# A change to a kernel

A Trainium2 kernel in Tile. Each change is traced through the code before it is run; then its result is given, and at the end why.

## The inputs

From the reference program:

~~~python
D_MODEL = 2048
BATCH = 1
SEQ = 512
DEPTH = 1
DEC_BATCH = 8
DEC_SEQ = 16
PAST_LEN = 512
CHUNK = 64
QBLOCK = 128
HEAD_DIM = 128
SB_HEADS = 6
BAND_HEADS = 6
MEM_HEADS = 4
SB_WIDTH = SB_HEADS * HEAD_DIM
BAND_WIDTH = BAND_HEADS * HEAD_DIM
MEM_WIDTH = MEM_HEADS * HEAD_DIM
N_MEM = 256
BAND_LEFT_CHUNKS = 8
BAND_ROWS = BAND_LEFT_CHUNKS * CHUNK
MAX_REL = 256
IN_WIDTH = 4 * SB_WIDTH + 4 * BAND_WIDTH + 2 * MEM_WIDTH + 3 * D_MODEL
RMS_EPS = 1e-6
NEG_INF = -1e30
kernel_name = "sandwich_gated_stickbreak_chunkband_stream_step"
_drawn_inputs = setup_inputs
def setup_inputs(seed: int = 0) -> dict:
    key = jax.random.key(seed)
    ks = jax.random.split(key, 24)
    nrm = lambda k, shape, scale: jax.random.normal(k, shape, jnp.float32) * scale
    band_rows = min(BAND_ROWS, PAST_LEN)
    return {
        'x_prompt': nrm(ks[0], (BATCH, SEQ, D_MODEL), 1.0),
        'x_sample': nrm(ks[1], (DEC_BATCH, DEC_SEQ, D_MODEL), 1.0),
        'cache_sb_k': nrm(ks[2], (DEPTH, DEC_BATCH, PAST_LEN, SB_HEADS, HEAD_DIM), 1.0),
        'cache_sb_v': nrm(ks[3], (DEPTH, DEC_BATCH, PAST_LEN, SB_HEADS, HEAD_DIM), 1.0),
        'cache_band_k': nrm(ks[4], (DEPTH, DEC_BATCH, band_rows, BAND_HEADS, HEAD_DIM), 1.0),
        'cache_band_v': nrm(ks[5], (DEPTH, DEC_BATCH, band_rows, BAND_HEADS, HEAD_DIM), 1.0),
        'cache_mem_k': nrm(ks[6], (DEPTH, DEC_BATCH, N_MEM, MEM_HEADS, HEAD_DIM), 1.0),
        'cache_mem_v': nrm(ks[7], (DEPTH, DEC_BATCH, N_MEM, MEM_HEADS, HEAD_DIM), 1.0),
        'mem_prompt': nrm(ks[8], (BATCH, N_MEM, D_MODEL), 1.0),
        'g_pre': 1.0 + nrm(ks[9], (DEPTH, D_MODEL), 0.02),
        'w_in': nrm(ks[10], (DEPTH, D_MODEL, IN_WIDTH), D_MODEL ** -0.5),
        'rel_bias': nrm(ks[11], (DEPTH, BAND_HEADS, 2 * MAX_REL + 1), 0.1),
        'g_mem': 1.0 + nrm(ks[12], (DEPTH, D_MODEL), 0.02),
        'w_mem_kv': nrm(ks[13], (DEPTH, D_MODEL, 2 * MEM_WIDTH), D_MODEL ** -0.5),
        'w_up_sb': nrm(ks[14], (DEPTH, SB_WIDTH, D_MODEL), SB_WIDTH ** -0.5),
        'w_up_band': nrm(ks[15], (DEPTH, BAND_WIDTH, D_MODEL), BAND_WIDTH ** -0.5),
        'w_up_mem': nrm(ks[16], (DEPTH, MEM_WIDTH, D_MODEL), MEM_WIDTH ** -0.5),
        'w_out': nrm(ks[17], (DEPTH, D_MODEL, D_MODEL), D_MODEL ** -0.5),
        'g_post': 1.0 + nrm(ks[18], (DEPTH, D_MODEL), 0.02),
    }
def setup_inputs(seed=0):
    import zlib
    import numpy as np
    out = dict(_drawn_inputs(seed))
    spreads = {}
    factors = {'rel_bias': 4.855, 'g_mem': 2.902, 'g_post': 4.021}
    for name, (base, spread) in spreads.items():
        noise = np.random.default_rng([zlib.crc32(name.encode()), seed]).standard_normal(out[name].shape)
        drawn = base * np.exp(spread * noise) if base else spread * noise
        out[name] = __import__('jax').numpy.asarray(drawn.astype(out[name].dtype))
    for name, factor in factors.items():
        out[name] = (out[name] * factor).astype(out[name].dtype)
    return out
~~~

## The kernel

This version passes the check below. Parts that the changes do not touch are left out, as marked.

~~~python
from contextlib import ExitStack
import concourse.bass as bass
import concourse.tile as tile
from concourse import mybir
from concourse.masks import make_identity
from concourse._compat import with_exitstack
F32 = mybir.dt.float32
F32R = mybir.dt.float32r
AF = mybir.ActivationFunctionType
ALU = mybir.AluOpType
AX = mybir.AxisListType
PSUM = bass.MemoryType.PSUM
DRAM = bass.MemoryType.DRAM
P = 128
D = 2048
KB = D // P
KH = KB // 2
TP = 512
NB = 8
TS = 16
NT = TP + NB * TS
HF = NT // 2
PAST = 512
NMEM = 256
REL = 256
EXT = 656
EPS = 1e-6
NEG = -1e30
SCALE = 128.0 ** -0.5
B = dict(wr=3, wh=4, wl=4, kc=2, kt=4, vc=8, b=2, e=2, raw=1, q=1, k=1, v=1, wt=1)
BESIDE = 24
PACE = 8
FIRST = 4
ORDER = (0, 6, 1, 12, 2, 7, 3, 13, 4, 8, 5, 14, 9, 15, 10, 11)
C_SB, C_BD, C_MM, C_GATE = 0, 3072, 6144, 7168
# ... lines 36 to 43 left out
):
    nc = tc.nc
    PE, ACT, DVE, POOL, SP = nc.tensor, nc.scalar, nc.vector, nc.gpsimd, nc.sync
    KQ = SP
    x_p = x_prompt[0]
    x_s = x_sample.rearrange("b t d -> (b t) d")
    w_in, w_kv, w_o = w_in[0], w_mem_kv[0], w_out[0]
    pw = ctx.enter_context(tc.tile_pool(name="pw", bufs=2))
    const = ctx.enter_context(tc.tile_pool(name="const", bufs=1))
    xs = ExitStack()
    xpool = xs.enter_context(tc.tile_pool(name="xpool", bufs=1, side="right", reuse_waits="tile"))
    dpool = ctx.enter_context(tc.tile_pool(name="dpool", bufs=1, space=DRAM))
    ident = const.tile([P, P], F32, name="ident")
    make_identity(nc, ident)
    msb = const.tile([P, P], F32, name="msb")
    nsb = const.tile([P, P], F32, name="nsb")
    mbd = const.tile([P, P], F32, name="mbd")
    xq = [[None, None], [None, None]]
    for i, j in ((0, 0), (0, 1), (1, 0), (1, 1)):
        xq[i][j] = tuple(xpool.tile([P, KH, HF], F32R, name=f"x{n}{i}{j}") for n in "hl")
    rext_d = dpool.tile([6, EXT], F32, name="rext_d")
    kv_d = dpool.tile([NMEM, 1024], F32, name="kv_d")
    st_d = [dpool.tile([P, TS + 512], F32, name=f"st_d{h}") for h in range(6)]
    keys_d = [dpool.tile([P, NB, (NMEM if i >= 12 else PAST)], F32, name=f"keys_d{i}") for i in range(16)]
    osg_d = [dpool.tile([P, NT], F32, name=f"osg_d{i}") for i in range(16)]
    b12_d = dpool.tile([P, KH, HF], F32, name="b12_d")
    raw_d = [[dpool.tile([P, NT], F32, name=f"raw_d{n}_{h}") if n in (0, 3) or n == 1 and h < 12 else None for h in range(16)]
             for n in range(4)]
    nat_d = [[dpool.tile([NT, P], F32, name=f"nat_d{n}_{h}") for h in range(12)] for n in range(2)]
    sig_d = [dpool.tile([P, NT], F32, name=f"sig_d{i}") for i in range(3 * KB)]
    def ext_ap(h, off, dims):
        t = rext_d[h:h + 1, off:off + 1]
        return bass.AP(tensor=t.tensor, offset=t.offset, ap=dims)
    def rows_of(prompt, sample, t):
        return prompt[t * P:(t + 1) * P] if t < 4 else sample
    def by_stream(ap):
        return ap.rearrange("p (a j i) -> p j a i", a=2, i=TS)
    def by_group(ap):
        return ap.rearrange("p (j a i) -> p j a i", a=2, i=TS)
    def split(hi, lo, src):
        ACT.copy(hi, src)
        DVE.tensor_tensor(lo, src, hi.bitcast(F32), op=ALU.subtract)
    class Slab:
        def __init__(self, tiles, step):
            self.tiles, self.step = tiles, step
        def __getitem__(self, at):
            return self.tiles[at[1] // self.step][:, at[1] % self.step]
    def parts_of(srcs, pool=None, bufs=None):
        hs, ls = [], []
        for src in srcs:
            shape = list(src.shape)
            wh = (pool or pw).tile(shape, F32R, tag="wh", name="wh", bufs=bufs or B["wh"])
            wl = (pool or pw).tile(shape, F32R, tag="wl", name="wl", bufs=bufs or B["wl"])
            split(wh, wl, src)
            hs.append(wh)
            ls.append(wl)
        step = srcs[0].shape[1]
        return Slab(hs, step), Slab(ls, step)
    def load_w(src, shape, pool=None, bufs=None):
        raw = pw.tile(shape, F32, tag="wr", name="wr", bufs=B["wr"])
        SP.dma_start(raw, src)
        step = 512 // shape[2]
        return parts_of([raw[:, k:min(k + step, shape[1])] for k in range(0, shape[1], step)], pool, bufs)
    def rms_scale(ss, pool, tag):
        t = pool.tile([P, 4], F32, tag=tag, name=tag)
        v, s, r, q = (t[:, i:i + 1] for i in range(4))
        DVE.tensor_scalar(v, ss, 1.0 / D, EPS, op0=ALU.mult, op1=ALU.add)
        ACT.activation(s, v, AF.Sqrt)
        DVE.reciprocal(r, s)
        DVE.tensor_tensor(q, r, r, op=ALU.mult)
        DVE.tensor_tensor(q, q, v, op=ALU.mult)
        DVE.tensor_scalar(q, q, -0.5, 1.5, op0=ALU.mult, op1=ALU.add)
        DVE.tensor_tensor(r, r, q, op=ALU.mult)
        return r
    def last_on(engine):
        return next(i for i in reversed(nc.cur_bb.bb.instructions) if i.engine == engine.engine)
    last_mm, back = None, False
    psx = ExitStack()
    ps_acc = psx.enter_context(tc.tile_pool(name="ps_acc", bufs=2, space=PSUM))
    ps_a = psx.enter_context(tc.tile_pool(name="ps_a", bufs=4, space=PSUM))
    def bank(name, own=False):
        return ps_a.tile([P, 512], F32, tag="ps" if own else "pa", name=name, bufs=1 if own else 3)
    def mm3(out, ah, al, bh, bl, start, stop):
        PE.matmul(out, ah, bh, start=start, stop=False)
        PE.matmul(out, ah, bl, start=False, stop=False)
        PE.matmul(out, al, bh, start=False, stop=stop)
# ... lines 130 to 143 left out
    def proj(*args):
        for _ in proj_steps(*args):
            pass
    def x_proj_steps(col, acc):
        nonlocal last_mm, back
        steps, back = proj_steps(w_in, col, KB, x_src, acc, 8, back), False
        for _ in range(KB // 4):
            with tc.issue_after(last_mm or last_on(PE)):
                next(steps)
            last_mm = last_on(PE)
            yield
    def x_src(k):
        h, l = ([xq[k // KH][j][n][:, k % KH] for j in range(2)] for n in range(2))
        return h, l
    def new_acc():
        return ps_acc.tile([P, 2, 512], F32, tag="acc", name="acc")
    def halves(t):
        return t.rearrange("p (s n) -> p s n", s=2)
    with ExitStack() as m0:
        pm = m0.enter_context(tc.tile_pool(name="pm", bufs=1))
        rb = pm.tile([6, 2 * REL + 1], F32, name="rb")
        rext = pm.tile([6, EXT], F32, name="rext")
        def sumsq(xr):
            junk = pm.tile([P, D], F32, tag="junk", name="junk")
            ss = pm.tile([P, 1], F32, tag="ss", name="ss", bufs=2)
            ACT.activation(junk, xr, AF.Square, accum_out=ss)
            return ss
        def raw_rows():
            return pm.tile([P, D], F32, tag="xr", name="xr", bufs=4)
        gm = pm.tile([KB, P], F32, name="gm")
        SP.dma_start(gm, g_mem.rearrange("l (k p) -> (l k) p", p=P))
        grow = pm.tile([1, D], F32, name="grow")
        SP.dma_start(grow, g_pre[0:1, :])
        ones = pm.tile([1, P], F32, name="ones")
        POOL.memset(ones, 1.0)
        mem = [raw_rows() for _ in range(2)]
        def load_mem(q):
            for t in range(2):
                SP.dma_start(mem[t][:, q * 512:(q + 1) * 512], mem_prompt[0, t * P:(t + 1) * P, q * 512:(q + 1) * 512])
# ... lines 183 to 185 left out
        gT = pm.tile([P, KB], F32, name="gT")
        DVE.tensor_copy(gT, tp[:, :KB])
        mh = pm.tile([P, KB, NMEM], F32R, name="mh")
        ml = pm.tile([P, KB, NMEM], F32R, name="ml")
        def mem_blocks(k0):
            tp = bank("tp", k0 % 8 == 6).rearrange("p (k n) -> p k n", k=2)
            for kk in range(2):
                k = k0 + kk
                for t in range(2):
                    PE.transpose(tp[:, kk, t * P:(t + 1) * P], mem[t][:, k * P:(k + 1) * P], ident)
                g = gT[:, k:k + 1]
                ACT.activation(mh[:, k], tp[:, kk], AF.Copy, scale=g)
                DVE.scalar_tensor_tensor(ml[:, k], tp[:, kk], g, mh[:, k].bitcast(F32),
                                         op0=ALU.mult, op1=ALU.subtract)
        mtmp = pm.tile([P, P], F32, tag="junk", name="mtmp")
        POOL.memset(mtmp, 1.0)
        POOL.affine_select(mtmp, mtmp, pattern=[[-TS, NB], [-1, TS]], compare_op=ALU.is_gt,
                           fill=0.0, base=0, channel_multiplier=1)
        POOL.affine_select(mtmp, mtmp, pattern=[[TS, NB], [0, TS]], compare_op=ALU.is_ge,
                           fill=0.0, base=TS - 1, channel_multiplier=-1)
# ... lines 206 to 208 left out
        ntmp = pm.tile([P, P], F32, tag="junk", name="ntmp")
# ... lines 210 to 215 left out
        gbx = pm.tile([P, D], F32, name="gbx")
        mr = []
        def mem_rms():
            for t in range(2):
                mr.append(rms_scale(sumsq(mem[t]), pm, f"rsm{t}"))
        xrs = []
        def load_x(t):
            xrs.append(raw_rows())
            SP.dma_start(xrs[t], rows_of(x_p, x_s, t))
# ... lines 225 to 239 left out
        def load_bias():
            SP.dma_start(rb, rel_bias[0])
            DVE.tensor_copy(rext[:, 0:384], rb[:, 129:513])
            DVE.tensor_copy(rext[:, 384:EXT], rb[:, 512:513].to_broadcast([6, EXT - 384]))
            POOL.dma_start(rext_d, rext)
            for h in range(6):
                POOL.dma_start(st_d[h].rearrange("(b t) n -> b t n", t=TS),
                               ext_ap(h, 112, [[0, NB], [1, TS], [1, TS + 512]]))
        extra = {}
        def spread_g():
            for n in range(4):
                t = bank("gb", n == 3)
                PE.matmul(t, ones, grow[:, n * 512:(n + 1) * 512], start=True, stop=True)
                ACT.copy(gbx[:, n * 512:(n + 1) * 512], t)
        for at, f in (*((0, lambda q=q: load_mem(q)) for q in range(1, 4)), (2, spread_g),
                      *((at, lambda t=t: load_x(t)) for t, at in enumerate((4, 5, 7, 8, 9))), (6, mem_rms),
                      *((at, lambda t=t: norm_x(t)) for t, at in enumerate((5, 6, 8, 9, 10))), (15, load_bias)):
            extra.setdefault(at, []).append(f)
        for cb in range(2):
# ... lines 259 to 271 left out
            kv = pm.tile([P, 2, 512], F32, tag="kv", name="kv")
# ... lines 273 to 276 left out
    stg = ctx.enter_context(tc.tile_pool(name="stg", bufs=3))
    def zero_padded(nkb):
        qm = pa.tile([P, 4, 64], F32, name=f"qm{nkb}")
        wTm = pa.tile([P, nkb, 4, 64], F32, name="wTm")
        for t in (qm, wTm):
            POOL.memset(t, 0.0)
        return qm, wTm
    def masked(t, lead):
        ap = t[:, 0, 0, 0:TS] if lead else t[:, 0, 0:TS]
        part = list(ap.ap[0])
        n = (lead or 1) * 4
        return bass.AP(tensor=ap.tensor, offset=ap.offset, ap=[part, [64, n], [48, 2], [1, TS]])
    def ins_of(x):
        return x.ins if hasattr(x, "ins") else x
    def interleave(*gens):
        gens = list(gens)
        while gens:
            for g in list(gens):
                try:
                    next(g)
                except StopIteration:
                    gens.remove(g)
    def loaded(n, h):
        t = pa.tile([P, NT], F32, tag=f"l{n}", name=f"l{n}")
        SP.dma_start(t, raw_d[n][h])
        return t
    def head_g(h):
        sg = pa.tile([P, NT], F32, tag="sg", name="sg", bufs=2)
        SP.dma_start(sg, raw_d[3][h])
        return sg
    def split_q(t, need_new=True):
        qh = pa.tile([P, TP], F32R, tag="qh", name="qh")
        ql = pa.tile([P, TP], F32R, tag="ql", name="ql")
        split(qh, ql, t[:, :TP])
        qr = None
        if need_new:
            qr = pa.tile([P, P], F32, tag="qr", name="qr")
            ACT.copy(by_group(qr), by_stream(t[:, TP:]))
        DVE.tensor_copy(masked(qm, 0), by_stream(t[:, TP:]))
        return qh, ql, qr
    def split_v(nat):
        vh = pa.tile([P, 4, P], F32R, tag="vh", name="vh")
        vl = pa.tile([P, 4, P], F32R, tag="vl", name="vl")
        n = nat.shape[1]
        split(vh[:, :n], vl[:, :n], nat)
        return vh, vl
    def w_tiles():
        return (pa.tile([P, 1024], F32R, tag="wth", name="wth", bufs=B["wt"]), pa.tile([P, 1024], F32R, tag="wtl", name="wtl", bufs=B["wt"]))
    def causal_prompt(q, k, v, sg, kind, strip):
        qh, ql, kh, kl, vh, vl = *q, *k, *v
        def weights(qb):
# ... lines 328 to 332 left out
            b = pa.tile([P, NT], F32, tag="b", name="b", bufs=B["b"])
            if kind == "sb":
                e = pa.tile([P, NT], F32, tag="e", name="e", bufs=B["e"])
# ... lines 336 to 346 left out
        def tiles(pair):
            w = [t.rearrange("p (k n) -> p k n", n=256) for t in w_tiles()]
            for t in w:
                POOL.memset(t[:, 2 * pair + 1, 0:P].bitcast(F32), 0.0)
            return w
        def turn(w, qb, b):
            tp = bank("tp")
            for kb in range(qb + 1):
                PE.transpose(tp[:, kb * P:(kb + 1) * P], b[:, kb * P:(kb + 1) * P], ident)
            c = slice(qb % 2 * P, (qb % 2 + 1) * P)
            split(w[0][:, :qb + 1, c], w[1][:, :qb + 1, c], tp[:, :(qb + 1) * P].rearrange("p (k n) -> p k n", n=P))
        def values(w, pair):
            o = bank("o")
            nkb = 2 * pair + 2
            for kb in range(nkb):
                mm3(o[:, :256], vh[:, kb], vl[:, kb], w[0][:, kb], w[1][:, kb], kb == 0, kb == nkb - 1)
            c = slice(pair * 256, pair * 256 + 256)
            DVE.tensor_tensor(sg[:, c], o[:, :256], sg[:, c], op=ALU.mult)
# ... lines 365 to 382 left out
    def stick(b, e, n):
        DVE.tensor_tensor_scan(e[:, 0:n][:, ::-1], e[:, 0:n][:, ::-1], e[:, 0:n][:, ::-1], 1.0,
                               op0=ALU.mult, op1=ALU.bypass)
        DVE.tensor_tensor(b[:, 0:n - 1], b[:, 0:n - 1], e[:, 1:n], op=ALU.mult)
    def softmax(p, s, scale=1.0):
        t = pa.tile([P, 3], F32, tag="sm", name="sm", bufs=4)
        DVE.tensor_reduce(t[:, 0:1], s, op=ALU.max, axis=AX.X, negate=True)
        if scale != 1.0:
            DVE.tensor_scalar(t[:, 0:1], t[:, 0:1], scale, None, op0=ALU.mult)
        ACT.activation(p, s, AF.Exp, bias=t[:, 0:1], scale=scale, accum_out=t[:, 1:2])
        DVE.reciprocal(t[:, 2:3], t[:, 1:2])
        DVE.tensor_scalar(p, p, t[:, 2:3], None, op0=ALU.mult)
    def mem_prompt_att(q, k, v, sg):
        qh, ql, kh, kl, vh, vl = *q, *k, *v
        wth, wtl = (t.rearrange("p (k n) -> p k n", n=512) for t in w_tiles())
        def turn(qb, b):
            tp = bank("tp")
            for kb in range(2):
                PE.transpose(tp[:, kb * P:(kb + 1) * P], b[:, kb * P:(kb + 1) * P], ident)
            c = slice(qb * P, (qb + 1) * P)
            split(wth[:, :, c], wtl[:, :, c], tp[:, :NMEM].rearrange("p (k n) -> p k n", n=P))
        for qb in range(4):
# ... lines 405 to 409 left out
            b = pa.tile([P, NT], F32, tag="b", name="b", bufs=B["b"])[:, :NMEM]
# ... lines 411 to 418 left out
    def sample_score(ck, qr, kr, kind, strips, left):
        nc_ = ck.shape[2]
        new = kind != "mm"
        def load_k(b):
            t = pa.tile([P, 32, 32], F32, tag="kc", name="kc", bufs=B["kc"])[:, :2 * nc_ // 32]
            t = t.rearrange("p c i -> p (c i)")
            SP.dma_start(t.rearrange("p (b n) -> p b n", b=2), ck[:, b:b + 2])
            return t
        s = bank("s", True)
        for par in range(2):
            kts = []
            for j in range(0, 4, 2):
                kc = load_k(4 * par + j)
                for h in range(2):
                    kt = pa.tile([P, TP], F32, tag="kt", name="kt", bufs=B["kt"])[:, :nc_]
# ... lines 434 to 436 left out
            def score(j):
                return PE.matmul(s[32 * j:32 * j + 32, :nc_], qm[:, j, par * 32:par * 32 + 32], kts[j],
                                 start=par == 0, stop=par == 1, tile_position=(0, 32 * j))
# ... lines 440 to 443 left out
        at = "b" if kind == "sb" else "e"
        b = pa.tile([P, NT], F32, tag=at, name=at, bufs=B[at])[:, :NT if new else nc_]
# ... lines 446 to 448 left out
        if kind == "sb":
            e = pa.tile([P, NT], F32, tag="e", name="e", bufs=B["e"])
# ... lines 451 to 463 left out
    def sample_out(cv, vn, sg, left, head):
# ... lines 465 to 468 left out
        for b_ in range(NB):
            t = pa.tile([P, 4, P], F32, tag="vc", name="vc", bufs=B["vc"])[:, :nkb]
# ... lines 471 to 477 left out
        if new:
            t2 = bank("t2")
            PE.transpose(t2[:, :P], b[:, TP:], ident)
            wn = pa.tile([P, P], F32, tag="wn", name="wn")
# ... lines 482 to 495 left out
        on = pa.tile([P, P], F32, tag="on", name="on")
# ... lines 497 to 503 left out
    def tokens(t):
        return t.rearrange("l b t h e -> (l b t) h e")
    def causal_head(i):
        kind, h = ("sb", i) if i < 6 else ("bd", i - 6)
        cv = (cache_sb_v, cache_band_v)[i // 6]
        kp, vp, ks, vs = (tokens(t)[:, h] for t in ((sbk_p, sbv_p, sbk_s, sbv_s), (bdk_p, bdv_p, bdk_s, bdv_s))[i // 6])
        strip, strips = None, None
        if kind == "bd":
            strip = pa.tile([P, 512], F32, tag="strip", name="strip")
            SP.dma_start(strip, ext_ap(h, 0, [[1, P], [1, 512]]))
            st = pa.tile([P, TS + 512], F32, tag="st1", name="st1")
            SP.dma_start(st, st_d[h])
            st2 = pa.tile([P, P], F32, tag="st2", name="st2")
# ... lines 517 to 522 left out
        nat = pa.tile([P, 4, P], F32, tag="nat", name="nat")
        SP.dma_start(nat, nat_d[1][i][:TP].rearrange("(t p) e -> p t e", p=P))
        POOL.dma_start(vp.rearrange("(t p) e -> p t e", p=P), nat)
        vn = pa.tile([P, P], F32, tag="vn", name="vn", bufs=2)
# ... lines 527 to 531 left out
        kh = pa.tile([P, TP], F32R, tag="kh", name="kh")
        kl = pa.tile([P, TP], F32R, tag="kl", name="kl")
# ... lines 534 to 536 left out
        kn = pa.tile([P, P], F32, tag="knT", name="knT")
# ... lines 538 to 542 left out
    def mem_head(h):
        vn = pa.tile([P, 4, P], F32, tag="nat", name="vnm")[:, :2]
        kn = pa.tile([P, NT], F32, tag="l2", name="knm")[:, :NMEM].rearrange("p (t e) -> p t e", t=2)
# ... lines 546 to 552 left out
        qh, ql, _ = split_q(qt, False)
        kh = pa.tile([P, TP], F32R, tag="kh", name="kh")[:, :NMEM]
        kl = pa.tile([P, TP], F32R, tag="kl", name="kl")[:, :NMEM]
# ... lines 556 to 562 left out
    tpool = gs.enter_context(tc.tile_pool(name="tpool", bufs=1, reuse_waits="tile"))
    def operand(n, pool):
        return tuple(pool.tile([P, KH, HF], F32R, name=f"t{c}{n}") for c in "hl")
    def put_sig(i, sig, queue=ACT):
        queue.dma_start(sig_d[i], sig)
    def gate_steps(i, queue=ACT):
        acc = new_acc()
        yield from x_proj_steps(C_GATE + i * P, acc)
        sig = stg.tile([P, NT], F32, tag="sig", name="sig")
        ACT.activation(halves(sig), acc[:, :, :HF], AF.Sigmoid)
        put_sig(i, sig, queue)
    t2, t1 = operand(2, tpool), operand(1, tpool)
    tpool2 = gs.enter_context(tc.tile_pool(name="tpool2", bufs=1, reuse_waits="tile"))
    t3, t4 = b12, operand(4, tpool2)
    sw = gs.enter_context(tc.tile_pool(name="sw", bufs=1, reuse_waits="tile"))
    def staged(slab):
        if slab:
            return sw.tile([P, 2, HF], F32, tag="wr2", name="r3", bufs=B["wr"])
        return sw.tile([P, 2, HF], F32, tag="rx", name="rx")
    def sums(k):
        r2, r1, r4 = (sw.tile([P, 2, HF], F32, tag="ws", name="rs", bufs=3) for _ in range(3))
        r3 = staged(k < 6)
        ks = slice(k, k + 2)
        for eng, t, q in ((POOL, r4, b21), (DVE, r1, b11), (DVE, r3, b12), (DVE, r2, b22)):
            eng.tensor_tensor(t, q[0][:, ks].bitcast(F32), q[1][:, ks].bitcast(F32), op=ALU.add)
        POOL.dma_start(b12_d[:, ks], r3)
        for t, x, y in ((r1, r3, r1), (r3, r2, r3), (r2, r2, r1), (r4, r4, r2)):
            DVE.tensor_tensor(t, x, y, op=ALU.subtract)
        for t, r in ((t1, r1), (t2, r2), (t4, r4)):
            split(t[0][:, ks], t[1][:, ks], r)
        return lambda: split(t3[0][:, ks], t3[1][:, ks], r3)
    third = []
    for i in range(FIRST):
        for _ in gate_steps(i):
            pass
        third.append(sums(2 * i))
    def load_quads(col, places=(0, 1, 0, 1)):
        raws = []
        for h in range(2):
            for c in range(2):
                pool, n = ((pw, "wr"), (sw, "wr2"))[places[2 * h + c]]
                t = pool.tile([P, 4, 2 * P], F32, tag=n, name=n, bufs=B["wr"])
                r = (h * KH + c * 4) * P
                SP.dma_start(t, w_in[r:r + 4 * P, col:col + 2 * P].rearrange("(k p) c -> p k c", p=P))
                raws.append(t)
        return [[[raws[2 * h + c][:, :, b * P:(b + 1) * P] for c in range(2)] for h in range(2)] for b in range(2)]
    def pieces(t):
        return [t[:, 4 * c:4 * c + 4] for c in range(2)]
    def block_pair(col, put, first=False, last=False):
        (a11, a12), (a21, a22) = load_quads(col, (0, 0, 0, 1) if first else (0, 1, 0, 1))
        def comb(eng, a, b, op):
            t = sw.tile([P, KH, P], F32, tag="ws", name="ws", bufs=3)
            for c, o in enumerate(pieces(t)):
                eng.tensor_tensor(o, a[c], b[c], op=op)
            return pieces(t)
        def product(bank_, w, x, first):
            wh, wl = parts_of(w)
            for k in range(KH):
                for n, (a, b) in enumerate(((wh, x[0]), (wh, x[1]), (wl, x[0]))):
                    PE.matmul(bank_, a[:, k], b[:, k], start=first and k == 0 and n == 0, stop=k == KH - 1 and n == 2,
                              skip_group_check=not first)
        def half(own=False):
            return bank("q", own)[:, :HF]
        o0, o1 = (stg.tile([P, NT], F32, tag="sig", name="sig") for _ in range(2))
        lo, hi = slice(0, HF), slice(HF, NT)
        def add(t, q):
            DVE.tensor_tensor(t, t, q, op=ALU.add)
# ... lines 630 to 666 left out
    def put_gate(i):
        def put(n, t, q):
            if q is None:
                ACT.activation(t, t, AF.Sigmoid)
            else:
                ACT.activation(t[:, HF:], t[:, HF:], AF.Sigmoid)
                ACT.activation(t[:, :HF], q, AF.Sigmoid)
            put_sig(i + n, t)
        return put
    def put_raw(n, h):
        def put(b, t, q):
            if q is not None:
                ACT.copy(t[:, :HF], q)
            if n == 3:
                u = sw.tile([P, NT], F32, tag="sl", name="sl")
# ... lines 682 to 684 left out
            if n in (1, 2):
                u = sw.tile([P, NT], F32, tag="sl", name="nl")
# ... lines 687 to 693 left out
    def cut_keys(i, b0, n):
        src, h = ((cache_sb_k, i), (cache_band_k, i - 6), (cache_mem_k, i - 12))[min(i // 6, 2)]
        for a in range(4):
            SP.dma_start(keys_d[i][32 * a:32 * a + 32, b0:b0 + n].rearrange("j b (c i) -> j (b c) i", i=32),
                         src[0, b0:b0 + n, :, h, 32 * a:32 * a + 32].rearrange("b (c j) i -> j (b c) i", j=32))
    gates = [*range(KB), *range(2 * KB, 3 * KB), *range(KB, 2 * KB)]
    pairs = [(c + 768 * n + h * P, put_raw(n, i + h)) for c, i in ((C_BD, 6), (C_SB, 0)) for n in range(4) for h in range(0, 6, 2)]
    pairs += [(C_MM + 512 * n + h * P, put_raw(3 * n, 12 + h)) for n in range(2) for h in range(0, 4, 2)]
    pairs += [(C_GATE + i * P, put_gate(i)) for i in gates[FIRST:-BESIDE:2]]
    cuts = [(i, b, 2) for i in ORDER for b in range(0, NB, 2)]
    for n, (col, put) in enumerate(pairs):
        block_pair(col, put, n == 0, n == len(pairs) - 1)
        with tc.issue_after(last_on(SP)):
            for _ in range(2):
                if n and cuts:
# ... lines 709 to 711 left out
    br = ExitStack()
    branches = ((w_up_sb, 6, 0, 0), (w_up_mem, 4, 12, 2 * KB), (w_up_band, 6, 6, KB))
    def fill_steps(done):
        for i in gates[-BESIDE:]:
            yield from gate_steps(i, POOL)
        xs.close()
        pm = ctx.enter_context(tc.tile_pool(name="mraw", bufs=1, side="right", reuse_waits="tile"))
        merged = pm.tile([P, KB, NT], F32, name="merged")
        po = br.enter_context(tc.tile_pool(name="osgp", bufs=6, side="right", reuse_waits="tile"))
        def load_o(i):
            r = po.tile([P, NT], F32, tag="sig", name="or", bufs=4)
            SP.dma_start(r, osg_d[i])
            hh = po.tile([P, NT], F32R, tag="oh", name="oh")
            ll = po.tile([P, NT], F32R, tag="ol", name="ol")
            split(hh, ll, r)
            return hh, ll
        for n, (w_up, nh, i0, g0) in enumerate(branches):
            while not done.issuperset(range(i0, i0 + nh)):
                yield
            parts = [load_o(i0 + h) for h in range(nh)]
            def o_src(k):
                return [[t[:, j * HF:(j + 1) * HF] for j in range(2)] for t in parts[k]]
            for j in (k + i for k in range(KH) for i in (0, KH)):
                yield from up_steps(w_up, nh, o_src, j, n, merged[:, j], g0, po)
        up_done.append(merged)
    def up_steps(w_up, nh, src, j, n, m, g0, po):
        nonlocal last_mm
        acc = new_acc()
        steps = proj_steps(w_up[0], j * P, nh, src, acc)
        for _ in range((nh + 3) // 4):
            with tc.issue_after(last_mm):
                next(steps)
            last_mm = last_on(PE)
            yield
        sig = po.tile([P, NT], F32, tag="sig", name="sig", bufs=4)
        SP.dma_start(sig, sig_d[g0 + j])
        if n == 0:
            DVE.tensor_tensor(halves(m), acc[:, :, :HF], halves(sig), op=ALU.mult)
        else:
            DVE.tensor_tensor(halves(sig), acc[:, :, :HF], halves(sig), op=ALU.mult)
            POOL.tensor_tensor(m, m, sig, op=ALU.add)
    up_done = []
    with tc.tile_pool(name="att", bufs=1, reuse_waits="tile") as pa:
# ... lines 755 to 757 left out
        def fill(n=1):
            for _ in range(n):
                next(filler, None)
        for n, h in enumerate(ORDER):
            with tc.issue_after(last_mm or last_on(PE)):
                prompt, score, out = causal_head(h) if h < 12 else mem_head(h - 12)
            fill()
            parts_, due = [rest, prompt, score], 0
            while parts_:
                for g in list(parts_):
                    with tc.issue_after(last_mm or last_on(PE)):
                        if next(g, parts_) is parts_:
                            parts_.remove(g)
# ... lines 771 to 776 left out
        for _ in rest:
            pass
        done.add(ORDER[-1])
        for _ in filler:
            pass
    merged = up_done[0]
    (a11, a21), (a12, a22) = ([merged[:, k * KH:(k + 1) * KH, t * 256:(t + 1) * 256] for t in range(2)] for k in range(2))
# ... lines 784 to 786 left out
    pg = ctx.enter_context(tc.tile_pool(name="pg", bufs=1, reuse_waits="tile"))
    t1s = ctx.enter_context(tc.tile_pool(name="pt1", bufs=1, reuse_waits="tile"))
    t0s = ExitStack()
    t0p = t0s.enter_context(tc.tile_pool(name="pt0", bufs=1, reuse_waits="tile"))
    py = ctx.enter_context(tc.tile_pool(name="py", bufs=1, side="right", reuse_waits="tile"))
    ps_y = ctx.enter_context(tc.tile_pool(name="ps_y", bufs=1, space=PSUM, reuse_waits="tile"))
    C = 512
    behind = last_on(SP)
    sh, sl = (pg.tile([P, KB, P], F32R, name=f"s{n}") for n in "hl")
    tw = [p.tile([P, KH, C], F32, name="tw") for p in (t0p, t1s)]
    def rows(raw):
        h, l = (pg.tile([P, KH, 256], F32R, tag=f"g{n}", name=f"g{n}", bufs=2) for n in "hl")
        for k in range(0, KH, 2):
            split(h[:, k:k + 2], l[:, k:k + 2], raw[:, k:k + 2])
        return h, l
    def rowsum(out, a, b, op, eng=DVE):
        for k in range(0, KH, 2):
            ks = slice(k, k + 2)
            eng.tensor_tensor(out[:, ks], a[:, ks], b[:, ks], op=op)
    g1h, g1l = (pg.tile([P, KH, 256], F32R, tag=f"g{n}", name=f"g{n}", bufs=2) for n in "hl")
    g5h, g5l = (pg.tile([P, KH, 256], F32R, tag=f"g{n}", name=f"g{n}", bufs=2) for n in "hl")
    for k in range(KH):
        split(g1h[:, k], g1l[:, k], a11[:, k])
        DVE.tensor_tensor(a21[:, k], a21[:, k], a22[:, k], op=ALU.add)
        split(g5h[:, k], g5l[:, k], a21[:, k])
        for i in (k, KH + k):
            split(sh[:, i], sl[:, i], ms[:, i])
    gpb = py.tile([P, D], F32, name="gpb")
    SP.dma_start(gpb, g_post[0:1, :].to_broadcast([P, D]))
    yt = [py.tile([P, D], F32, name=f"yt{t}") for t in range(5)]
    ssq = py.tile([P, 5, 4], F32, name="ssq")
    part = py.tile([P, 5], F32, name="part")
    def w_at(half, g, right, k):
        c = (2 * g + right) * C
        r = (half * KH + k) * P
        return w_o[r:r + 2 * P, c:c + C].rearrange("(k p) c -> p k c", p=P)
    def slab(half, g, right, k):
        t = pw.tile([P, 2, C], F32, tag="wr", name="wr", bufs=B["wr"])
        SP.dma_start(t, w_at(half, g, right, k))
        return t
    def cut(t, *where):
        return parts_of([t[:, n:n + 1] for n in range(2)], *where)
    def at(g, right):
        return slice((2 * g + right) * C, (2 * g + right + 1) * C)
    def times(acc, gh, gl, c, k0, parts, first, last):
        wh, wl = parts
        for n in range(2):
            k = k0 + n
            mm3(acc, gh[:, k, c], gl[:, k, c], wh[:, n], wl[:, n], first and k % KH == 0, last and k % KH == KH - 1)
    tok = [slice(i * P, (i + 1) * P) for i in range(2)]
    everything = slice(0, P)
    def square(t, cs, src):
        sq = stg.tile([P, NT], F32, tag="sig", name="sq")
        n = cs.start // C
        ACT.activation(sq[:, :C], src, AF.Square, scale=D ** -0.5, accum_out=ssq[:, t, n:n + 1])
    def scale(t, cs, src):
        DVE.scalar_tensor_tensor(yt[t][:, cs], src, -0.5, gpb[:, cs], op0=ALU.mult, op1=ALU.mult)
    owed = []
    def done_at(t, cs):
        owed.append((t, cs))
    def settle(n=20):
        for t, cs in owed[:n]:
            square(t, cs, yt[t][:, cs])
            scale(t, cs, yt[t][:, cs])
        del owed[:n]
    def add(t, cs, src, other=None):
        DVE.tensor_tensor(yt[t][:, cs], src, yt[t][:, cs] if other is None else other, op=ALU.add)
    ya = [[ps_y.tile([P, C], F32, name=f"ya{g}{i}") for i in range(2)] for g in range(2)]
    def pair_banks():
        return [ps_y.tile([P, C], F32, tag="cc", name="cc", bufs=2) for _ in range(2)]
    def one_bank():
        return ps_y.tile([P, C], F32, tag="cs", name="cs", bufs=2)
    for g in range(2):
        cs1, cs2 = at(g, 0), at(g, 1)
        s = one_bank()
        for k in range(0, KH, 2):
            r = slab(0, g, 0, k)
            with tc.issue_after(behind):
                SP.dma_start(tw[g][:, k:k + 2], w_at(0, g, 1, k))
            p = cut(r)
            DVE.tensor_tensor(tw[g][:, k:k + 2], tw[g][:, k:k + 2], r, op=ALU.subtract)
            for i in range(2):
                times(ya[g][i], g1h, g1l, tok[i], k, p, True, True)
            times(s, sh, sl, everything, k, p, True, True)
        for i in range(2):
            ACT.copy(yt[i][:, cs1], ya[g][i])
        for c in (cs1, cs2):
            ACT.copy(yt[4][:, c], s)
    rowsum(a21, a21, a11, ALU.subtract)
    g6 = rows(a21)
    for g in range(2):
        cs1, cs2 = at(g, 0), at(g, 1)
        s, cc = one_bank(), pair_banks()
        for k in range(0, KH, 2):
            p = cut(tw[g][:, k:k + 2])
            r = slab(1, g, 1, k)
            DVE.tensor_tensor(tw[g][:, k:k + 2], r, tw[g][:, k:k + 2], op=ALU.subtract)
            times(s, sh, sl, everything, k, p, True, True)
            for i in range(2):
                times(cc[i], g5h, g5l, tok[i], k, p, True, True)
        for i in range(2):
            ACT.copy(yt[2 + i][:, cs2], cc[i])
        add(4, cs2, s)
    def into(g, gh, gl, k, p, which=(0, 1)):
        wh, wl = p
        for i in which:
            for n in range(2):
                a, b = gh[:, k + n, tok[i]], gl[:, k + n, tok[i]]
                for l, r in ((a, wh), (a, wl), (b, wh)):
                    PE.matmul(ya[g][i], l, r[:, n], start=False, stop=k + n == KH - 1 and r is wh and l is b,
                              skip_group_check=True)
    for g in range(2):
        for k in range(0, KH, 2):
            into(g, *g6, k, cut(tw[g][:, k:k + 2]))
        for i in range(2):
            add(i, at(g, 1), ya[g][i], yt[2 + i][:, at(g, 1)])
    g2 = rows(a12)
    rowsum(a11, a22, a21, ALU.subtract)
    rowsum(a21, a12, a21, ALU.subtract)
    g3 = rows(a21)
    for g in range(2):
        s, cc = one_bank(), pair_banks()
        for k in range(0, KH, 2):
            r = slab(1, g, 0, k)
            p = cut(r)
            DVE.tensor_tensor(tw[g][:, k:k + 2], r, tw[g][:, k:k + 2], op=ALU.subtract)
            times(s, sh, sl, everything, KH + k, p, True, True)
            for i in range(2):
                times(cc[i], *g2, tok[i], k, p, True, True)
        for i in range(2):
            add(i, at(g, 0), cc[i])
        add(4, at(g, 0), s)
        for i in (0, 1, 4):
            done_at(i, at(g, 0))
    g7 = rows(a11)
    for g in range(2):
        s, cc = one_bank(), pair_banks()
        def third(k):
            r = slab(1, g, 1, k)
            q = slab(0, g, 1, k)
            p = cut(r)
            DVE.tensor_tensor(q, r, q, op=ALU.subtract)
            times(s, sh, sl, everything, KH + k, p, True, True)
            for i in range(2):
                times(cc[i], *g3, tok[i], k, p, True, True)
            return q
        q = third(0)
        for k in range(0, KH, 2):
            p = cut(q)
            if k + 2 < KH:
                q = third(k + 2)
            into(g, *g7, k, p)
        settle()
        for i in range(2):
            add(i, at(g, 1), cc[i])
        add(4, at(g, 1), s)
        for i in range(2):
            add(2 + i, at(g, 1), ya[g][i])
        for i in (0, 1, 4, 2, 3):
            done_at(i, at(g, 1))
    def finish(t):
        n = py.tile([P, 4], F32, tag="n", name="n", bufs=2)
        v, s_, r, q = (n[:, i:i + 1] for i in range(4))
        DVE.tensor_tensor(v, ssq[:, t, 2:3], part[:, t:t + 1], op=ALU.add)
        ACT.activation(s_, v, AF.Sqrt)
        DVE.reciprocal(r, s_)
        DVE.scalar_tensor_tensor(q, r, r, v, op0=ALU.mult, op1=ALU.mult)
        DVE.scalar_tensor_tensor(q, q, -3.0, r, op0=ALU.add, op1=ALU.mult)
        if t == 4:
            for c in (slice(n * C, (n + 1) * C) for n in range(4)):
                ACT.activation(yt[t][:, c], yt[t][:, c], AF.Copy, scale=q)
            POOL.dma_start(yt[t], rows_of(x_p, x_s, t), accum_op=ALU.add)
            POOL.dma_start(rows_of(y_p[0], y_s.rearrange("b t d -> (b t) d"), t), yt[t])
            return
        for c in (slice(n * C, (n + 1) * C) for n in range(4)):
            DVE.scalar_tensor_tensor(yt[t][:, c], yt[t][:, c], q, xres[:, t, c], op0=ALU.mult, op1=ALU.add)
            SP.dma_start(y_p[0, t * P:(t + 1) * P, c], yt[t][:, c])
    def sum_but(t):
        DVE.tensor_tensor(part[:, t:t + 1], ssq[:, t, 0:1], ssq[:, t, 1:2], op=ALU.add)
        DVE.scalar_tensor_tensor(part[:, t:t + 1], part[:, t:t + 1], EPS, ssq[:, t, 3:4], op0=ALU.add, op1=ALU.add)
    g4 = rows(a22)
    xres = merged.rearrange("p k n -> p (k n)").rearrange("p (t d) -> p t d", t=5)
    for t in range(4):
        SP.dma_start(xres[:, t], x_p[t * P:(t + 1) * P])
    for k in range(0, KH, 2):
        into(0, *g4, k, cut(tw[0][:, k:k + 2]))
        settle(2)
    for i in range(2):
        square(2 + i, at(0, 0), ya[0][i])
        scale(2 + i, at(0, 0), ya[0][i])
    settle()
    for t in (0, 1, 4, 2, 3):
        sum_but(t)
    t0s.close()
    pl = ctx.enter_context(tc.tile_pool(name="pl", bufs=1, reuse_waits="tile"))
    slabs = [(k, cut(tw[1][:, k:k + 2], *((pl, 4) if k >= 4 else ()))) for k in range(0, KH, 2)]
    for t in (4, 0, 1):
        finish(t)
    for i in range(2):
        for k, p in slabs:
            into(1, *g4, k, p, (i,))
        scale(2 + i, at(1, 0), ya[1][i])
        square(2 + i, at(1, 0), ya[1][i])
        finish(2 + i)
_INS = ['x_prompt', 'x_sample', 'cache_sb_k', 'cache_sb_v', 'cache_band_k', 'cache_band_v',
        'cache_mem_k', 'cache_mem_v', 'mem_prompt', 'g_pre', 'w_in', 'rel_bias', 'g_mem',
        'w_mem_kv', 'w_up_sb', 'w_up_band', 'w_up_mem', 'w_out', 'g_post']
_OUTS = [(1, 512, 2048), (8, 16, 2048)] + [(1, 1, 512, 6, 128)] * 4 + [(1, 1, 256, 4, 128)] * 2 \
    + [(1, 8, 16, 6, 128)] * 4
def kernel(**inputs):
# ... lines 997 to 1001 left out
    for name in _INS:
        a = np.ascontiguousarray(inputs[name])
        arrays[f"in_{name}_dram"] = a
        args.append(nc.dram_tensor(f"in_{name}_dram", a.shape, mybir.dt.from_np(a.dtype), kind="ExternalInput").ap())
    for i, shape in enumerate(_OUTS):
        args.append(nc.dram_tensor(f"out_{i}_dram", shape, F32, kind="ExternalOutput").ap())
# ... lines 1008 to 1012 left out
~~~

## The check

Each version is built for the chip and then run in the instruction-level simulator with its race detector on. The run must end, and the outputs must be finite and agree with the reference within bounds. A version can fail by a data race, a semaphore race, a deadlock, NaN or inf, wrong values, a read of memory that it has not written, or a refusal by the build. The simulator fills memory that was never written with NaN and refuses most reads of bytes that still belong to an earlier tile. Tile gives a tile its slot at its first write; tiles of one tag take their slots in the order in which the code first writes them, while other ready work may be reordered; a deadlock over slots is found when the kernel is built. The race detector takes semaphore waits and drains, with what follows from them, as order. Queue order serves between TensorE's matmuls and transposes, except in the row-tile case below; on another engine it does not order a compute instruction's write after an earlier compute instruction's read, whatever the distance. It also counts as data races, when nothing orders them, two engines on one PSUM bank and 32-partition quadrant, reads included; two matmuls from different row tiles of one tiling mode into one bank and quadrant; and two Pool instructions in which different Q7 cores both read or both write the same 16 partitions, the cores being counted from each operand's start partition. A wait on an engine's compute instruction covers its earlier compute instructions. Most reads of SBUF or PSUM bytes last written under another tensor's name are refused, padding included.

## Change 1, to the kernel above

~~~diff
--- before.py
+++ after.py
@@ -719,7 +719,7 @@
         merged = pm.tile([P, KB, NT], F32, name="merged")
         po = br.enter_context(tc.tile_pool(name="osgp", bufs=6, side="right", reuse_waits="tile"))
         def load_o(i):
-            r = po.tile([P, NT], F32, tag="sig", name="or", bufs=4)
+            r = po.tile([P, NT], F32, tag="or", name="or", bufs=4)
             SP.dma_start(r, osg_d[i])
             hh = po.tile([P, NT], F32R, tag="oh", name="oh")
             ll = po.tile([P, NT], F32R, tag="ol", name="ol")
@@ -743,7 +743,7 @@
                 next(steps)
             last_mm = last_on(PE)
             yield
-        sig = po.tile([P, NT], F32, tag="sig", name="sig", bufs=4)
+        sig = stg.tile([P, NT], F32, tag="sig", name="sig")
         SP.dma_start(sig, sig_d[g0 + j])
         if n == 0:
             DVE.tensor_tensor(halves(m), acc[:, :, :HF], halves(sig), op=ALU.mult)
@@ -808,7 +808,8 @@
     for k in range(KH):
         split(g1h[:, k], g1l[:, k], a11[:, k])
         DVE.tensor_tensor(a21[:, k], a21[:, k], a22[:, k], op=ALU.add)
-        split(g5h[:, k], g5l[:, k], a21[:, k])
+        ACT.activation(g5h[:, k], a21[:, k], AF.Copy, scale=-1.0)
+        DVE.scalar_tensor_tensor(g5l[:, k], a21[:, k], -1.0, g5h[:, k].bitcast(F32), op0=ALU.mult, op1=ALU.subtract)
         for i in (k, KH + k):
             split(sh[:, i], sl[:, i], ms[:, i])
     gpb = py.tile([P, D], F32, name="gpb")
@@ -826,6 +827,11 @@
         return t
     def cut(t, *where):
         return parts_of([t[:, n:n + 1] for n in range(2)], *where)
+    def cut_q(q):
+        wh, wl = ([pw.tile([P, 1, C], F32R, tag=n, name=n, bufs=B[n]) for _ in range(2)] for n in ("wh", "wl"))
+        for n in range(2):
+            split(*(w[n].rearrange("p k (h c) -> p (k h) c", c=q.shape[3]) for w in (wh, wl)), q[:, n])
+        return Slab(wh, 1), Slab(wl, 1)
     def at(g, right):
         return slice((2 * g + right) * C, (2 * g + right + 1) * C)
     def times(acc, gh, gl, c, k0, parts, first, last):
@@ -845,9 +851,10 @@
     def done_at(t, cs):
         owed.append((t, cs))
     def settle(n=20):
-        for t, cs in owed[:n]:
-            square(t, cs, yt[t][:, cs])
-            scale(t, cs, yt[t][:, cs])
+        with tc.issue_after(last_on(ACT)), tc.issue_after(last_on(DVE)):
+            for t, cs in owed[:n]:
+                square(t, cs, yt[t][:, cs])
+                scale(t, cs, yt[t][:, cs])
         del owed[:n]
     def add(t, cs, src, other=None):
         DVE.tensor_tensor(yt[t][:, cs], src, yt[t][:, cs] if other is None else other, op=ALU.add)
@@ -864,7 +871,7 @@
             with tc.issue_after(behind):
                 SP.dma_start(tw[g][:, k:k + 2], w_at(0, g, 1, k))
             p = cut(r)
-            DVE.tensor_tensor(tw[g][:, k:k + 2], tw[g][:, k:k + 2], r, op=ALU.subtract)
+            DVE.tensor_tensor(tw[g][:, k:k + 2], r, tw[g][:, k:k + 2], op=ALU.subtract)
             for i in range(2):
                 times(ya[g][i], g1h, g1l, tok[i], k, p, True, True)
             times(s, sh, sl, everything, k, p, True, True)
@@ -879,14 +886,13 @@
         s, cc = one_bank(), pair_banks()
         for k in range(0, KH, 2):
             p = cut(tw[g][:, k:k + 2])
-            r = slab(1, g, 1, k)
-            DVE.tensor_tensor(tw[g][:, k:k + 2], r, tw[g][:, k:k + 2], op=ALU.subtract)
+            POOL.dma_start(tw[g][:, k:k + 2], w_at(1, g, 1, k), accum_op=ALU.add)
             times(s, sh, sl, everything, k, p, True, True)
             for i in range(2):
                 times(cc[i], g5h, g5l, tok[i], k, p, True, True)
         for i in range(2):
             ACT.copy(yt[2 + i][:, cs2], cc[i])
-        add(4, cs2, s)
+        DVE.tensor_tensor(yt[4][:, cs2], yt[4][:, cs2], s, op=ALU.subtract)
     def into(g, gh, gl, k, p, which=(0, 1)):
         wh, wl = p
         for i in which:
@@ -900,50 +906,79 @@
             into(g, *g6, k, cut(tw[g][:, k:k + 2]))
         for i in range(2):
             add(i, at(g, 1), ya[g][i], yt[2 + i][:, at(g, 1)])
+    def quarters(ks, cols):
+        n = 1024 // (cols.stop - cols.start)
+        t = merged[:, ks, cols]
+        return [t[:, i:i + n].rearrange("p (k h) c -> p k h c", k=2) for i in range(0, ks.stop - ks.start, n)]
+    def fetch(g, n, q):
+        for i in range(2):
+            SP.dma_start(q[:, i], w_at(0, g, 1, 2 * n)[:, i].rearrange("p (h c) -> p h c", c=q.shape[3]))
+    def less(t, g, right, k):
+        with tc.issue_after(last_on(ACT)):
+            ACT.activation(t, t, AF.Copy, scale=-1.0)
+        w = w_at(1, g, right, k)
+        if len(t.shape) == 3:
+            POOL.dma_start(t, w, accum_op=ALU.add)
+        else:
+            for i in range(2):
+                POOL.dma_start(t[:, i], w[:, i].rearrange("p (h c) -> p h c", c=t.shape[3]), accum_op=ALU.add)
+    first, second = slice(0, KH), slice(KH, KB)
+    lower, upper = slice(0, 256), slice(256, TP)
     g2 = rows(a12)
     rowsum(a11, a22, a21, ALU.subtract)
     rowsum(a21, a12, a21, ALU.subtract)
     g3 = rows(a21)
+    q12 = [quarters(second, lower) + quarters(first, upper), quarters(slice(0, KB), slice(TP, NT)) + quarters(first, lower)]
+    for n in range(4):
+        fetch(0, n, q12[0][n])
+    for n in range(2):
+        fetch(1, n, q12[1][n])
     for g in range(2):
         s, cc = one_bank(), pair_banks()
         for k in range(0, KH, 2):
             r = slab(1, g, 0, k)
             p = cut(r)
-            DVE.tensor_tensor(tw[g][:, k:k + 2], r, tw[g][:, k:k + 2], op=ALU.subtract)
             times(s, sh, sl, everything, KH + k, p, True, True)
             for i in range(2):
                 times(cc[i], *g2, tok[i], k, p, True, True)
+            if g:
+                less(q12[0][k // 2], 0, 1, k)
+            else:
+                less(tw[0][:, k:k + 2], 0, 0, k)
         for i in range(2):
             add(i, at(g, 0), cc[i])
         add(4, at(g, 0), s)
         for i in (0, 1, 4):
             done_at(i, at(g, 0))
     g7 = rows(a11)
+    for n in range(2, 4):
+        fetch(1, n, q12[1][n])
     for g in range(2):
         s, cc = one_bank(), pair_banks()
-        def third(k):
-            r = slab(1, g, 1, k)
-            q = slab(0, g, 1, k)
-            p = cut(r)
-            DVE.tensor_tensor(q, r, q, op=ALU.subtract)
+        for k in range(0, KH, 2):
+            p = cut(slab(1, g, 1, k))
             times(s, sh, sl, everything, KH + k, p, True, True)
             for i in range(2):
                 times(cc[i], *g3, tok[i], k, p, True, True)
-            return q
-        q = third(0)
-        for k in range(0, KH, 2):
-            p = cut(q)
-            if k + 2 < KH:
-                q = third(k + 2)
-            into(g, *g7, k, p)
-        settle()
+            if g:
+                less(tw[1][:, k:k + 2], 1, 0, k)
+            else:
+                less(q12[1][k // 2], 1, 1, k)
+            settle(k // 2)
         for i in range(2):
             add(i, at(g, 1), cc[i])
         add(4, at(g, 1), s)
+        for i in (0, 1, 4):
+            done_at(i, at(g, 1))
+    g4 = rows(a22)
+    for g in range(2):
+        for k in range(0, KH, 2):
+            into(g, *g7, k, cut_q(q12[g][k // 2]))
+            if not g:
+                settle(k // 2)
         for i in range(2):
             add(2 + i, at(g, 1), ya[g][i])
-        for i in (0, 1, 4, 2, 3):
-            done_at(i, at(g, 1))
+            done_at(2 + i, at(g, 1))
     def finish(t):
         n = py.tile([P, 4], F32, tag="n", name="n", bufs=2)
         v, s_, r, q = (n[:, i:i + 1] for i in range(4))
@@ -952,36 +987,37 @@
         DVE.reciprocal(r, s_)
         DVE.scalar_tensor_tensor(q, r, r, v, op0=ALU.mult, op1=ALU.mult)
         DVE.scalar_tensor_tensor(q, q, -3.0, r, op0=ALU.add, op1=ALU.mult)
-        if t == 4:
-            for c in (slice(n * C, (n + 1) * C) for n in range(4)):
+        cols = [slice(n * C, (n + 1) * C) for n in range(4)]
+        if t in (0, 1, 4):
+            for c in cols:
                 ACT.activation(yt[t][:, c], yt[t][:, c], AF.Copy, scale=q)
             POOL.dma_start(yt[t], rows_of(x_p, x_s, t), accum_op=ALU.add)
             POOL.dma_start(rows_of(y_p[0], y_s.rearrange("b t d -> (b t) d"), t), yt[t])
             return
-        for c in (slice(n * C, (n + 1) * C) for n in range(4)):
-            DVE.scalar_tensor_tensor(yt[t][:, c], yt[t][:, c], q, xres[:, t, c], op0=ALU.mult, op1=ALU.add)
+        for c in cols:
+            DVE.scalar_tensor_tensor(yt[t][:, c], yt[t][:, c], q, xres[:, t - 2, c], op0=ALU.mult, op1=ALU.add)
             SP.dma_start(y_p[0, t * P:(t + 1) * P, c], yt[t][:, c])
     def sum_but(t):
         DVE.tensor_tensor(part[:, t:t + 1], ssq[:, t, 0:1], ssq[:, t, 1:2], op=ALU.add)
         DVE.scalar_tensor_tensor(part[:, t:t + 1], part[:, t:t + 1], EPS, ssq[:, t, 3:4], op0=ALU.add, op1=ALU.add)
-    g4 = rows(a22)
-    xres = merged.rearrange("p k n -> p (k n)").rearrange("p (t d) -> p t d", t=5)
-    for t in range(4):
-        SP.dma_start(xres[:, t], x_p[t * P:(t + 1) * P])
+    settle()
+    for t in (4, 0, 1):
+        sum_but(t)
+    for t in (4, 0, 1):
+        with tc.issue_after(last_on(ACT)), tc.issue_after(last_on(DVE)):
+            finish(t)
+    xres = merged.rearrange("p k n -> p (k n)")[:, :2 * D].rearrange("p (t d) -> p t d", t=2)
+    for i in range(2):
+        SP.dma_start(xres[:, i], x_p[(2 + i) * P:(3 + i) * P])
     for k in range(0, KH, 2):
         into(0, *g4, k, cut(tw[0][:, k:k + 2]))
-        settle(2)
     for i in range(2):
         square(2 + i, at(0, 0), ya[0][i])
         scale(2 + i, at(0, 0), ya[0][i])
-    settle()
-    for t in (0, 1, 4, 2, 3):
-        sum_but(t)
+        sum_but(2 + i)
     t0s.close()
     pl = ctx.enter_context(tc.tile_pool(name="pl", bufs=1, reuse_waits="tile"))
-    slabs = [(k, cut(tw[1][:, k:k + 2], *((pl, 4) if k >= 4 else ()))) for k in range(0, KH, 2)]
-    for t in (4, 0, 1):
-        finish(t)
+    slabs = [(k, cut(tw[1][:, k:k + 2], *((pl, 4) if k < 4 else ()))) for k in range(0, KH, 2)]
     for i in range(2):
         for k, p in slabs:
             into(1, *g4, k, p, (i,))
~~~

### Trace

1. The hunks in order.
 - `load_o`: tag "sig" becomes "or", 4 bufs, pool `po`.
 - `up_steps`: `sig` moves from `po` to `stg`, tag "sig", 3 bufs.
 - g5: ACT and DVE now store minus a21.
 - `cut_q`: new, pw tags wh/wl.
 - `settle`: nested `issue_after` edges.
 - First loop: `tw` becomes r - tw.
 - Second loop: the DVE subtract becomes a Pool accumulate DMA, and `add(4, cs2, s)` becomes a subtract.
 - New `quarters`, `fetch`, `less`; `q12` are views of `merged`.
 - The g2 and g3 loops call `less`; g7 gets its own loop; `g4 = rows(a22)` moves up.
 - `finish`: t 0 and 1 join the accumulate path; `xres` shrinks to two rows; `sum_but` and the finishes move; `pl` takes k < 4.

2. Space and tags in `po`. Old "sig" held 4 x 640 x 4 = 10240 bytes per partition for two uses. "or" now holds 10240 and no "sig" remains in `po`. `stg` already had tag "sig" of the same shape. Growth is zero.

3. Can `sig` in `stg` run out of slots? Earlier writers are `gate_steps` and `block_pair`, later ones `square`. In `fill_steps` all gates precede all `up_steps`. For j = 0,1,2 the three slots are taken; j = 3 needs j = 0 released, by `DVE.tensor_tensor(halves(m), ...)` for n = 0, or by `POOL.tensor_tensor(m, m, sig, ...)` later. Both depend on accumulators and loads traced before j = 3, so code order is feasible. `sig_d[g0 + j]` is a DRAM tile written by the gates and read afterwards through a tracked dependency.

4. Signs, for one g. Let B11..B22 be `w_at(half, g, right, k)`.
 - Before: tw = B12 - B11 = T. Now tw = B11 - B12 = -T.
 - `g5h` = round(-a21), `g5l` = -a21 - g5h, so cc = (-S)(-T) = S T, unchanged.
 - s = x(-T), and `yt[4][:, cs2] - s` adds xT, unchanged.
 - The accumulate DMA gives tw = -T + B22, the old B22 - T.
 - `less` on tw: -tw + B21, the old B21 - tw. It runs for tw[0] in the g2 loop at g = 0 and for tw[1] in the g3 loop at g = 1, each k = 0,2,4,6 once.
 - q: `fetch` loads B12, `less` makes -B12 + B22, the old q. `fetch(g, n)` uses row 2n and `less` uses k = 2(k // 2), so the rows match.
 The products agree with those of the earlier version.

5. Does the accumulate overtake readers of tw? At k = 0, `cut(tw[g][:, 0:2])` has ACT and DVE read tw, then Pool's DMA writes it. Tile records the write after read and emits waits. `cut` for g6 reads later and waits for the DMA. In `less`, ACT's in-place negate is followed by the DMA and then by `cut`/`cut_q`, again tracked. Accumulate from Pool in fp32 is SWDGE's feature in the Trainium skill's DMA page, and its warning about overlapping accumulates does not apply, since each piece is accumulated after a completed predecessor and the halves `t[:, i]` are disjoint.

6. `quarters` by hand. Width 256: n = 4, two pieces [P,4,256] viewed as [P,2,2,256]. Width 128: n = 8, two pieces [P,8,128] viewed as [P,2,4,128]. From the printed unpacking, a11 is k 0-7 columns 0-255, a21 k 0-7 columns 256-511, a12 k 8-15 columns 0-255, a22 k 8-15 columns 256-511. So q12[0] is a12, a12, a21, a21 and q12[1] is two sample-column pieces, then a11, a11. Eight disjoint pieces, none in a22. Each `fetch` row is 512 floats as 2x256 or 4x128, matching w's [P,512].

7. Is any of those bytes still needed when overwritten? a12: read by `g2 = rows(a12)` and `rowsum(a21, a12, a21, ...)`, both before the fetch. a21: `g3 = rows(a21)` is before. Sample columns: `split(sh[:, i], ...)` reads `ms` far earlier; `ms` itself is defined in left-out lines, presumably these columns, and has no other printed use. a11: the n = 2,3 fetches of g = 1 come after `g7 = rows(a11)`. `less(q12[1][k // 2], ...)` runs in the g3 loop at g = 0, after those fetches. a22 is intact for `g4`. Each read-before-write pair is on one tensor, `merged`, so waits are generated and names agree.

8. `xres` is flat elements 0-4095 of merged, rows 0 to 6.4 at 640 each. It overlaps q12[0][2:4] and q12[1], all of which have been cut by the g7 loop in code; k >= 8 is untouched. `xres[:, t - 2]` for t = 2,3 gets x rows (2+i)P, correct.

9. g slots, two per tag: g1,g5; g6 takes g1's; g2 takes g5's; g3 takes g6's; g7 takes g2's; g4 takes g3's. g3's last use is the g3 loop, before `g4 = rows(a22)`, while g7 keeps the other slot. No cycle follows.

10. `cut_q`: four [P,1,512] tiles, two per tag, against four slots. Writes go to wh0, wl0, wh1, wl1 viewed [P,2,256] or [P,4,128]; `Slab(..., 1)` returns [P,512] as `into` expects. Both halves are fully written. F32R outputs are written by the same `split` as elsewhere.

11. Last slabs: k = 0,2 take four tiles per tag from `pl` (bufs 4), k = 4,6 take four from `pw`. The previous holders in `pw` end with `into(0, *g4, ...)`, traced earlier. `pl` lies in pt0's bytes, released when tw[0] is last cut; it is 16 KiB, the same as before. Does the changed order need a later release? No reader later than this point uses tw[0].

12. `settle` counts. After the g2 loop six are owed; k // 2 = 0,1,2,3 settles 6. At g3's g = 1 the three of at(0,1) go as 1 + 2. The three of at(1,1) go in g7's g = 0. Four of rows 2,3 remain for `settle()`. So ssq columns 0,1,2,3 are written for t 0,1,4 before `sum_but` and `finish`. For t = 2,3 columns 1 and 3 are settled, column 0 precedes `sum_but(2 + i)`, and column 2 precedes `finish`. Every yt piece is final when scaled: the add reading `yt[2 + i]` into `yt[i]` ran after g6, before any scaling.

13. `issue_after(last_on(...))` takes the last instruction already traced, so all these edges point forward and cannot close a cycle by themselves. ACT and DVE each keep a feasible code order.

14. PSUM: ya holds four banks, cc two, cs two, as before; `ya` is read by DVE between `into` rounds under tracked order. DVE's `yt[4] - s` has one PSUM input.

15. `finish` for 0,1: ACT scales, the DMA adds x, then the store DMA reads yt; the same chain of tracked dependencies on distinct yt tiles, with `rows_of` choosing the prompt rows.

16. Nothing found breaks. The riskiest access is `fetch` overwriting merged pieces while the operands are derived from them; `g2 = rows(a12)`, `g3 = rows(a21)` and `g7 = rows(a11)` preceding the fetches close it. The remaining risk is how the accumulate DMA and strided views are treated. The forecast is a pass.

Verdict before the run: it passes the check (chance of passing: 82 in 100).

### Result

The version passed the check.

## Why change 1 passed

A near version read memory that it had not written, or went out of bounds:

~~~text
RuntimeError: Attempt to read data for sbuf tensor ssq_20801 (id: 3018) accessed memory that's potentially conflicting with
  - ol_19864 (line 725, id: 2901)
~~~

From that version to this one:

~~~diff
--- before.py
+++ after.py
@@ -1002,5 +1002,5 @@
         DVE.scalar_tensor_tensor(part[:, t:t + 1], part[:, t:t + 1], EPS, ssq[:, t, 3:4], op0=ALU.add, op1=ALU.add)
     settle()
-    for t in (4, 0, 1, 2, 3):
+    for t in (4, 0, 1):
         sum_but(t)
     for t in (4, 0, 1):
@@ -1015,4 +1015,5 @@
         square(2 + i, at(0, 0), ya[0][i])
         scale(2 + i, at(0, 0), ya[0][i])
+        sum_but(2 + i)
     t0s.close()
     pl = ctx.enter_context(tc.tile_pool(name="pl", bufs=1, reuse_waits="tile"))
~~~

The easiest place to break was the moved statistics. `sum_but(t)` reads columns 0, 1 and 3 of `ssq`, and only `square` writes them, at `n = cs.start // C`. For t = 0, 1, 4, the settled pieces supply all four columns before `sum_but`. For t = 2, 3, the owed pieces give only columns 1 and 3. Column 0 comes from `square(2 + i, at(0, 0), ya[0][i])`, after the last `into(0, *g4, ...)`. The line `sum_but(2 + i)` now stands after that `square`; column 2 is written by `square(2 + i, at(1, 0), ya[1][i])` before `finish(2 + i)` reads it.

The near version ran `for t in (4, 0, 1, 2, 3): sum_but(t)` right after `settle()`, so rows 2 and 3 read column 0 before any write. Its message names `ssq_20801` against `ol_19864`, an `osgp` tile. Both `py` and `osgp` are pools on the right side, so the bytes still belonged to the older tile. The message does not print the column; column 0 of row 2 is the likely one, as t = 2 comes first.

The deciding rule comes from the check and the message: most reads of bytes still held by an earlier tile are refused, and this one was. The column count comes from the code.

The trace in hindsight. The forecast was right, and step 12 decided it: its counts of 6, then 1 + 2, 1 + 2 and four left recount correctly, and it places column 0 before `sum_but(2 + i)`.

Step 3 is false in "For j = 0,1,2 the three slots are taken; j = 3": the generator yields 0, 8, 1, 9, so j = 9 is the fourth.

Step 8 is false in "It overlaps q12[0][2:4] and q12[1]": `q12[1][1]` is rows 8 to 15, which elements 0 to 4095 do not reach.

Step 7 guessed at `ms` ("presumably these columns"), defined in left-out lines. The passing run settles, for the simulator, the doubt about accumulate DMAs and strided views; the chip was not run.

To carry over. When a partial sum is moved earlier, list which call writes each column it reads, for every row, and check that each call stands before the sum; rows finished later may lack one column.
